# A change to a kernel

A Trainium2 kernel in Tile. Each change is traced through the code before it is run; then its result is given, and at the end why.

## The inputs

From the reference program:

~~~python
D_MODEL = 1024
BATCH = 1
SEQ = 512
DEPTH = 1
GRID_W = 64
HEAD_DIM = 64
N_HEADS_DIL = 8
N_HEADS_NA = 8
WIDTH_DIL = N_HEADS_DIL * HEAD_DIM
WIDTH_NA = N_HEADS_NA * HEAD_DIM
DIL_PATTERNS = ((128, 1), (512, 4), (2048, 16))
QUERY_BLOCK = 64
NA_ROWS_MAX = 8
NA_COLS = 16
T5_BUCKETS = 32
T5_MAX_DISTANCE = 1024
D_FF = 2816
CONV_WIDTH = 3
RMS_EPS = 1e-6
IN_SPLITS = (WIDTH_DIL, WIDTH_DIL, WIDTH_DIL, WIDTH_NA, WIDTH_NA, WIDTH_NA, D_MODEL, D_MODEL)
IN_COLS = sum(IN_SPLITS)
DEPTH_2 = 2
CTX_LEN = 256
N_BRANCH = 3
BRANCH_W = 1024
Q_BLOCK = 128
EPS = 1e-6
ROPE_BASE = 10000.0
NEG_INF = -1e30
MLA_HEADS = 8
MLA_NOPE = 64
MLA_ROPE = 32
MLA_V = 128
MLA_Q_RANK = 384
MLA_KV_RANK = 256
DIFF_HEADS = 8
DIFF_HD = 64
DIFF_V = 2 * DIFF_HD
SWA_HEADS = 16
SWA_KV_HEADS = 4
SWA_GROUP = SWA_HEADS // SWA_KV_HEADS
SWA_HD = 64
WINDOW = 128
D_IN = sum(IN_SPLITS_2)
_drawn_inputs = setup_inputs
def setup_inputs(seed=0):
    out = dict(first_inputs(seed))
    for name, value in second_inputs(seed + 1).items():
        if name != "x":
            out[name + "_2"] = value
    return out
def setup_inputs(seed=0):
    import zlib
    import numpy as np
    out = dict(_drawn_inputs(seed))
    spreads = {}
    factors = {'g_mix': 8.0,
     'g_ffn': 3.898,
     'conv_b': 8.0,
     'g_final': 2.714,
     'b_mod_2': 5.188,
     'norm_g_2': 5.635,
     'mla_q_norm_2': 8.0,
     'mla_kv_norm_2': 8.0,
     'diff_lq1_2': 2.911,
     'diff_lk1_2': 8.0,
     'diff_lk2_2': 6.283,
     'diff_subln_2': 8.0,
     'swa_sink_2': 8.0,
     'final_norm_2': 2.865}
    for name, (base, spread) in spreads.items():
        noise = np.random.default_rng([zlib.crc32(name.encode()), seed]).standard_normal(out[name].shape)
        drawn = base * np.exp(spread * noise) if base else spread * noise
        out[name] = __import__('jax').numpy.asarray(drawn.astype(out[name].dtype))
    for name, factor in factors.items():
        out[name] = (out[name] * factor).astype(out[name].dtype)
    return out
~~~

## The kernel

This version passes the check below. Parts that the changes do not touch are left out, as marked.

~~~python
import math
from contextlib import ExitStack
import numpy as np
import concourse.bass as bass
import concourse.tile as tile
from concourse import mybir
F32 = mybir.dt.float32
F32R = mybir.dt.float32r
I32 = mybir.dt.int32
AF = mybir.ActivationFunctionType
ALU = mybir.AluOpType
AX = mybir.AxisListType
PSUM = bass.MemoryType.PSUM
DRAM = bass.MemoryType.DRAM
P = 128
D = 1024
S = 512
C = 256
KD = D // P
# ... lines 20 to 22 left out
EPS = 1e-6
# ... lines 24 to 31 left out
def _units():
# ... lines 33 to 35 left out
    def vhalves(name, key, layer, c0):
        add(name, 2048, lambda i: _cols(i[key][layer], _r(c0, c0 + 256)))
# ... lines 38 to 44 left out
    for g in range(4):
        grp(f"qn{g}", "w_in", 0, _r(1536 + g * P, 1536 + g * P + P))
        grp(f"kn{g}", "w_in", 0, _r(2048 + g * P, 2048 + g * P + P))
# ... lines 48 to 64 left out
    for l in range(2):
# ... lines 66 to 78 left out
        for g in range(4):
            def uq(i, l=l, g=g):
# ... lines 81 to 84 left out
            for e in range(2):
                add(f"uq{l}_{2 * g + e}", 384, lambda i, e=e, uq=uq: uq(i)[e])
# ... lines 87 to 102 left out
        for j in range(KD):
            rows = _y_rows(2)[j * P:j * P + P]
            grp(f"sq{l}_{j}", "w_in_2", l, o_sq + rows)
# ... lines 106 to 118 left out
def _vec_layout():
    lay, off = {}, 0
    for name, n in (("c", 8), ("b_ada", 48), ("g_mix", 8), ("g_ffn", 8), ("g_final", 8), ("c_2", 8), ("c_ctx_2", 8), ("b_mod_2", 48), ("norm_g_2", 16),
                    ("mla_q_norm_2", 6), ("mla_kv_norm_2", 4), ("diff_subln_2", 2), ("final_norm_2", 8)):
# ... lines 123 to 132 left out
def _consts():
# ... lines 134 to 136 left out
    mult = (np.abs(d) <= 64).astype(int) + ((np.abs(d) <= 256) & (d % 4 == 0)) + (d % 16 == 0)
# ... lines 138 to 148 left out
        st = np.clip(cq - 8, 0, 48)
# ... lines 150 to 160 left out
    one = np.ones((64, S), np.float32)
# ... lines 162 to 165 left out
    cm = np.ones((P, 2), np.float32)
# ... lines 167 to 196 left out
    a["lqk"] = np.stack([i["diff_lq1_2"], i["diff_lk1_2"], i["diff_lq2_2"], i["diff_lk2_2"]], 1).reshape(2, 256)
    a["sink"] = np.ascontiguousarray(i["swa_sink_2"])
    a.update(_consts())
    return a
class Weight:
    def __init__(self, prog, name):
        self.p, (self.off, self.n), self.parts = prog, prog.U[name], {}
    def cols(self, c, n):
        part = c // 512
        if part not in self.parts:
            self.parts[part] = self.load(part * 512, min(512, self.n - part * 512))
        hi, lo = self.parts[part]
        c -= part * 512
        return hi[:, c:c + n], lo[:, c:c + n]
    def load(self, c, n):
        p, nc = self.p, self.p.nc
        raw = p.t(p.wp, [P, 512], F32, "wraw", 3)
        nc.sync.dma_start(raw[:, :n], bass.AP(tensor=p.A["wst"].tensor, offset=self.off + c * P, ap=[[n, P], [1, n]]))
        if p.spare:
            p.spare -= 1
            hi = p.t(p.vp, [P, 512], F32R, "pth", p.npt)
            lo = p.t(p.vp, [P, 512], F32R, "ptl", p.npt)
        else:
            hi = p.t(p.wp, [P, 512], F32R, "whi", 5)
            lo = p.t(p.wp, [P, 512], F32R, "wlo", 5)
        nc.scalar.activation(hi[:, :n], raw[:, :n], AF.Copy)
        p.lo.tensor_tensor(lo[:, :n], raw[:, :n], hi[:, :n].bitcast(F32), op=ALU.subtract)
        return hi, lo
class Prog:
    def __init__(self, tc, A, out, stage=None):
        self.tc, self.nc, self.A, self.out, self.stage = tc, tc.nc, A, out, stage
        self.n = 0
        off, self.U = 0, {}
        for name, w, _ in _units():
            self.U[name] = (off, w)
            off += w * P
        self.lay, self.nvec = _vec_layout()
        self.bg, self.ahead, self.late = [], {}, []
        self.wide, self.turn = False, 0
        self.cur = None
        self.banks = dict(mm=3, t=1, pv=1, s=3)
        self.lo = self.nc.vector
        self.spare = 0
    def t(self, pool, shape, dt, tag, bufs=1):
        self.n += 1
        return pool.tile(shape, dt, tag=tag, name=f"{tag}_{self.n}", bufs=bufs)
    def ps(self, tag):
        if tag == "mm" and self.wide:
            self.turn += 1
            tag = ("mm", "s")[self.turn % 2]
        return self.t(self.pp, [P, 512], F32, tag, self.banks[tag])
    def page(self):
        return self.t(self.hlp, [P, 2, self.T], F32R, "hl", self.nhl)
    def f3(self):
        return self.t(self.fp, [P, self.T], F32, "f3", self.nf3)
    def p_(self):
        return self.t(self.fp, [P, self.T], F32, "p", self.np_)
    def st(self):
        return self.t(self.fp, [P, S], F32, "st", self.nst)
    def v(self, name, j=0, n=1):
        o, _ = self.lay[name]
        return self.vec[:, o + j:o + j + n]
    def w(self, name):
        return self.ahead.pop(name, None) or Weight(self, name)
    def load_ahead(self, names):
        for name in names:
            self.ahead[name] = Weight(self, name)
            self.ahead[name].cols(0, P)
    def mm3(self, ps, wh, wl, xh, xl, first, last):
        mm = self.nc.tensor.matmul
        mm(ps, wh, xh, start=first, stop=False)
        mm(ps, wl, xh, start=False, stop=False)
        mm(ps, wh, xl, start=False, stop=last)
    def proj(self, name, x, evac, kn=KD, m=P, ctx=False, k0=0, off=0, back=False, ranges=None):
        wt = self.w(name) if isinstance(name, str) else name
        for c0, n in ranges or ((0, S), (S, C))[:2 if ctx else 1][::-1 if back else 1]:
            ps = self.ps("mm")[:m, :n]
            cs = slice(c0, c0 + n)
            for k in range(kn):
                wh, wl = wt.cols(off + k * m, m)
                xh, xl = x[k0 + k] if isinstance(x[k0 + k], tuple) else (x[k0 + k][:, 0], x[k0 + k][:, 1])
                self.mm3(ps, wh, wl, xh[:, cs], xl[:, cs], k == 0, k == kn - 1)
                if k < kn - 1:
                    yield 3 * n * 0.424
            evac(ps, cs)
            yield 3 * n * 0.424
    def v_natural(self, name, x, evac, pairs, kn=KD):
        wt = self.w(name)
        for tks in pairs:
            ps = self.ps("mm")
            for half, tk in enumerate(tks):
                ts = slice(tk * P, tk * P + P)
                o = ps[:, half * 256:half * 256 + 256]
                for k in range(kn):
                    wh, wl = wt.cols(k * 256, 256)
                    xh, xl = x[k][:, 0, ts], x[k][:, 1, ts]
                    mm = self.nc.tensor.matmul
                    mm(o, xh, wh, start=k == 0, stop=False)
                    mm(o, xh, wl, start=False, stop=False)
                    mm(o, xl, wh, start=False, stop=k == kn - 1)
                    if half == 0 or k < kn - 1:
                        yield 3 * 109
            evac(tks, ps)
            yield 3 * 109
    def split(self, dst_h, dst_l, src, scale=None):
        nc = self.nc
        if scale is None:
            nc.scalar.activation(dst_h, src, AF.Copy)
            nc.vector.tensor_tensor(dst_l, src, dst_h.bitcast(F32), op=ALU.subtract)
        else:
            nc.scalar.activation(dst_h, src, AF.Copy, scale=scale)
            nc.vector.scalar_tensor_tensor(dst_l, src, scale, dst_h.bitcast(F32), op0=ALU.mult, op1=ALU.subtract)
    def split_page(self, pg, src, cs, rows=slice(0, P), scale=None):
        self.split(pg[rows, 0, cs], pg[rows, 1, cs], src, scale)
# ... lines 311 to 314 left out
    def run_pairs(self, gens, n=2):
        for i in range(0, len(gens), n):
            pair = gens[i:i + n]
            while pair:
                for g in list(pair):
                    if next(g, None) is None:
                        pair.remove(g)
    def fill(self, ns, *queues):
        while ns > 0:
            if self.cur is None:
                q = next((q for q in queues if q and (not isinstance(q[0], tuple) or q[0][0]())), None)
                if q is None:
# ... lines 327 to 333 left out
    def attend(self, heads, opt, opt_ns):
        nu = sum(len(h[2]) for h in heads)
        pend = None
        for i, (_, _, units) in enumerate(heads):
            mand = heads[i + 1][0]() if i + 1 < len(heads) else []
            mns = heads[i + 1][1] if i + 1 < len(heads) else 0
            for s_, v_ in units:
# ... lines 341 to 353 left out
                for g in late:
                    if next(g, 0) is None:
                        self.late.append(g)
            self.finish(mand)
        for _ in pend():
            self.fill(2000, opt)
        while self.late:
            self.late = [g for g in self.late if next(g, 0) is None]
# ... lines 362 to 366 left out
    def silu_row(self, name):
        nc = self.nc
        src = self.t(self.mp, [P, D], F32, "srow" + name)
        nc.sync.dma_start(src, bass.AP(tensor=self.A[name].tensor, offset=0, ap=[[0, P], [1, D]]))
        th = self.t(self.mp, [P, D], F32, "mraw", self.nraw)
        nc.scalar.activation(th, src, AF.Tanh, scale=0.5)
        nc.vector.scalar_tensor_tensor(src, th, 1.0, src, op0=ALU.add, op1=ALU.mult)
        return src
    def modvec(self, key, row, svecs, bias, outs, post=None, raws=None, pin=False):
# ... lines 376 to 383 left out
        for j in range(KD):
# ... lines 385 to 397 left out
            yield
# ... lines 399 to 401 left out
                self.bg.pop(0)
            else:
                n -= 1
    def drain(self):
        while self.bg:
            self.tick()
    def mod1(self, s, post=None, raws=None):
        return self.modvec("w_ada", s * D, [self.sc1], self.v("b_ada", 8 * s, 8), [self.ada[s]], post, raws)
    def mod2(self, l, s):
        nc = self.nc
        res = [self.t(self.cp, [P, 8], F32, f"mod{l}{v}{s}") for v in range(2)]
        def post(v, o):
            if s == 1:
                self.gain(res[v], "norm_g_2", o, 8 * l)
            elif s == 2:
                nc.vector.tensor_scalar(out=res[v][:, o], in0=res[v][:, o], scalar1=0.25, scalar2=None, op0=ALU.mult)
            if o.stop == KD:
                self.mods[l][v].append(res[v])
        return self.modvec("w_mod", (3 * l + s) * D, self.sc2, self.v("b_mod_2", 24 * l + 8 * s, 8), res, post, pin=True)
    def gain(self, sc, g, o=slice(0, 8), g0=0):
        self.nc.vector.scalar_tensor_tensor(sc[:, o], sc[:, o], 1.0, self.v(g, g0, 8)[:, o], op0=ALU.add, op1=ALU.mult)
    def sumsq(self, acc, x, tmp, scale=1.0, eng=None):
        nc = self.nc
        sq = tmp()[:, :x.shape[-1]]
        nc.scalar.activation(sq, x, AF.Square, scale=scale)
        if acc is None:
            return sq
        (eng or nc.vector).tensor_tensor(acc, acc, sq, op=ALU.add)
        return acc
    def sumsqs(self, xs, tmp):
        acc = None
        for x in xs:
            acc = self.sumsq(acc, x, tmp)
        return acc
    def tok_sum(self, acc, tag="t"):
        n = acc.shape[-1]
        ps = self.ps(tag)
        for t in range(n // P):
            self.nc.tensor.matmul(ps[:, t:t + 1], acc[:, t * P:t * P + P], self.ones[:, 0:1], start=True, stop=True)
        return ps[:, :n // P]
    def rstd(self, src, dim, src2=None, eps=None):
        nc = self.nc
        n = src.shape[-1]
        rt = self.t(self.sp, [P, 24], F32, "rstd", 3)
        v, r, q = rt[:, 0:n], rt[:, 8:8 + n], rt[:, 16:16 + n]
        if eps is None:
            nc.vector.tensor_scalar(out=v, in0=src, scalar1=1.0 / dim, scalar2=EPS, op0=ALU.mult, op1=ALU.add)
        else:
            nc.vector.scalar_tensor_tensor(v, src, 1.0 / dim, eps, op0=ALU.mult, op1=ALU.add)
        if src2 is not None:
            nc.vector.tensor_scalar(out=v, in0=v, scalar1=EPS, scalar2=None, op0=ALU.mult)
            nc.vector.scalar_tensor_tensor(v, src2, 1.0 / dim, v, op0=ALU.mult, op1=ALU.add)
        nc.vector.tensor_scalar(out=r.bitcast(I32), in0=v.bitcast(I32), scalar1=-0.5, scalar2=float(0x5f3759df),
                                op0=ALU.mult, op1=ALU.add)
        for _ in range(3):
            nc.vector.scalar_tensor_tensor(q, r, -0.5, v, op0=ALU.mult, op1=ALU.mult)
            nc.vector.tensor_tensor(q, q, r, op=ALU.mult)
            nc.vector.scalar_tensor_tensor(r, q, 1.5, r, op0=ALU.add, op1=ALU.mult)
        return r
    def bcast(self, r, tag="s"):
        n = r.shape[-1]
        ps = self.ps(tag)
        for t in range(n):
            self.nc.tensor.matmul(ps[:, t * P:t * P + P], r[:, t:t + 1].to_broadcast([P, P]), self.ident,
                                  start=True, stop=True)
        return ps[:, :n * P]
    def norm_tail(self, gens, xs, acc, ranges, tmp):
        rbs, r = [], None
        for i, (c0, n) in enumerate(ranges):
            cs = slice(c0, c0 + n)
            for k in range(KD):
                for g in gens:
                    next(g)
                if i and k == KD // 2:
                    rbs.append(self.bcast(r, "s"))
            for x in xs:
                self.sumsq(acc[:, cs], x[:, cs], tmp)
            r = self.rstd(self.tok_sum(acc[:, cs]), D)
        return rbs + [self.bcast(r, "s")]
    def modulate(self, x, rb, gs, shift, h, l, tmp):
        nc = self.nc
        y = tmp()[:, :x.shape[-1]]
        nc.vector.scalar_tensor_tensor(y, x, gs, rb, op0=ALU.mult, op1=ALU.mult)
        nc.scalar.activation(h, y, AF.Identity, bias=shift)
        nc.vector.scalar_tensor_tensor(l, y, shift, h.bitcast(F32), op0=ALU.add, op1=ALU.subtract)
    def small(self):
        return self.t(self.sp, [P, 16], F32, "m", 8)
    def scale_rows(self, p, r):
        if self.eng_norm == "act":
            self.nc.scalar.activation(p, p, AF.Copy, scale=r)
        else:
            self.nc.vector.tensor_scalar(out=p, in0=p, scalar1=r, scalar2=None, op0=ALU.mult)
    def biased_softmax(self, s, bias, n):
# ... lines 495 to 500 left out
        nc.vector.reciprocal(m[:, 2:3], m[:, 1:2])
        self.scale_rows(p, m[:, 2:3])
        return p
    def values(self, pv, pp, chunks, stat):
        mm = self.nc.tensor.matmul
# ... lines 506 to 514 left out
        def turn(grp):
            tp = self.ps("t")
            for o, _, ts, cols, _ in grp:
                for i, t in enumerate(ts):
                    self.nc.tensor.transpose(tp[:, o + i * P:o + i * P + P], pp[t][:, cols[i]:cols[i] + P], self.ident)
# ... lines 520 to 526 left out
        yield
        for i, grp in enumerate(grps):
            ph, pl = parts[i]
            for x_, wide in ((ph, True), (pl, False)):
                for o, w, ts, _, key in grp:
                    dst = pv[:, ts[0] * P:ts[0] * P + w]
                    first = i == 0 and o == 0 and wide
                    last = i == len(grps) - 1 and o == grp[-1][0] and not wide
                    for sv in stat(key)[:2 if wide else 1]:
                        mm(dst, sv, x_[:, o:o + w], start=first, stop=last)
# ... lines 537 to 539 left out
            if i < len(grps) - 1:
                yield
    def fold_pair(self, pv, par, y, view=lambda a: a):
        nc = self.nc
        keep, move = (slice(0, 64), slice(64, P)) if par == 0 else (slice(64, P), slice(0, 64))
        nc.scalar.activation(view(y[keep]), view(pv[move]), AF.Copy)
        nc.vector.tensor_tensor(view(y[keep]), view(pv[keep]), view(y[keep]), op=ALU.add)
    def v_pairs(self, v, ps):
        nc = self.nc
        src = ps.rearrange("p (a b d) -> p a b d", a=2, b=2)
        vv = v.rearrange("p (a e d) -> p a e d", a=2, e=4)
        hi = vv[:, :, 0:4:3, :]
        nc.scalar.activation(hi, src, AF.Copy)
        nc.vector.tensor_tensor(vv[:, :, 1:3, :], src, hi.bitcast(F32), op=ALU.subtract)
    def vtile(self, i):
        return self.t(self.xp, [P, S], F32, f"x{i % KD}").bitcast(F32R)
    def dilated(self, h, line, opt, opt_ns):
        nc = self.nc
        ys, st = [], {}
        def prep(hd):
# ... lines 560 to 562 left out
            q, k, lo = [self.page() for _ in range(3)]
            st["q", g], st["k", g] = q, (k, lo)
            ys.append(self.f3())
            def ev_q(ps, cs):
# ... lines 567 to 570 left out
            gens = [self.proj(f"qd{g}", h, ev_q), self.proj(f"kd{g}", h, ev_k)]
# ... lines 572 to 579 left out
        def unit(hd, qp):
            g, par = hd // 2, hd % 2
            pp = []
            def scores():
# ... lines 584 to 588 left out
                for t in (2 * qp, 2 * qp + 1):
                    s = self.ps("s")
                    ts = slice(t * P, t * P + P)
                    self.products(par, (q, k), [(s, ts, slice(0, S), (True, True))])
                    pp.append(self.biased_softmax(s, b[:, 128 * t:128 * t + 512], 512))
            def values():
                if qp == 0:
                    st["pv"] = self.ps("pv")
                v = st["v", g]
                o = hd % 4 * 128
                yield from self.values(st["pv"][:, 256 * qp:256 * qp + 256], pp, [((0, 1), (c * P, c * P), c) for c in range(4)],
                            lambda c: (v[c][:, o:o + 128],))
                if qp:
                    self.fold_pair(st["pv"][:, ::-1], par, ys[g])
# ... lines 603 to 607 left out
        gens = heads[0][0]()
# ... lines 609 to 614 left out
    def neighbours(self, h, opt, opt_ns):
        nc = self.nc
        ys, st = [], {}
# ... lines 618 to 621 left out
        def prep(hd):
# ... lines 623 to 625 left out
            q, k, lo = [self.page() for _ in range(3)]
# ... lines 627 to 633 left out
            def ev_q(ps, cs):
# ... lines 635 to 648 left out
            return [self.proj(f"qn{g}", h, ev_q),
                    self.proj(f"kn{g}", h, ev_k),
                    self.proj(f"vn{g}", h, ev_v)]
        def unit(hd, qp):
            g, par = hd // 2, hd % 2
            pp = []
            rng = [(max(t - 1, 0), min(t + 2, 4)) for t in (2 * qp, 2 * qp + 1)]
            def scores():
# ... lines 657 to 664 left out
                for i, t in enumerate((2 * qp, 2 * qp + 1)):
                    c0, c1 = rng[i]
                    n = (c1 - c0) * P
                    b0 = {0: 384, 3: 640}.get(t, 0)
                    s = self.ps("s")[:, :n]
                    ts, ks = slice(t * P, t * P + P), slice(c0 * P, c1 * P)
                    self.products(par, (q, k), [(s, ts, ks, (True, True))])
                    pp.append(self.biased_softmax(s, bt[:, b0:b0 + n], n))
            def values():
                if qp == 0:
                    st["pv"] = self.ps("pv")
# ... lines 676 to 679 left out
                yield from self.values(st["pv"][:, 256 * qp:256 * qp + 256], pp, ch, lambda c: (
                    va[c // 2][:, (c % 2) * 256 + par * 128:(c % 2) * 256 + par * 128 + 128],))
                if qp:
                    keep, move = (slice(0, 64), slice(64, P)) if par == 0 else (slice(64, P), slice(0, 64))
                    y, pv = fwd(ys[g]), own(st["pv"])
                    nc.scalar.activation(y[keep], pv[move], AF.Copy)
                    nc.vector.tensor_tensor(y[keep], pv[keep], y[keep], op=ALU.add)
# ... lines 687 to 693 left out
    def mixer1(self):
# ... lines 695 to 698 left out
        with ExitStack() as es:
            pool = lambda name, **kw: es.enter_context(tc.tile_pool(name=name, bufs=1, **kw))
# ... lines 701 to 708 left out
            for hf in range(2):
                cs, ps = slice(hf * 512, hf * 512 + 512), self.ps("mm")
# ... lines 711 to 725 left out
            rb = self.p_()
            nc.scalar.activation(rb, self.bcast(self.rstd(self.tok_sum(acc), D)), AF.Copy)
            ada = self.ada
            turn = [0]
            def raws():
                turn[0] += 1
                if turn[0] % 4:
                    return self.page().bitcast(F32).rearrange("p a n -> p (a n)")
# ... lines 734 to 741 left out
            for k in range(KD):
# ... lines 743 to 748 left out
                (nc.vector if k < 2 else nc.gpsimd).tensor_tensor(x[k], x[k], rb, op=ALU.mult)
# ... lines 750 to 753 left out
            for hf in range(2):
                ps = self.ps("pv")
# ... lines 756 to 762 left out
            def gate(j, b):
# ... lines 764 to 767 left out
                return self.proj(f"{('ga', 'gb')[b]}{j}", h, ev)
# ... lines 769 to 781 left out
            for j in range(KD):
                wt = self.w(f"br{j}")
                tt, gens = [], []
                for b in range(2):
# ... lines 786 to 789 left out
                    gens.append(self.proj(wt, y, ev, kn=4, k0=4 * b, off=512 * b))
# ... lines 791 to 798 left out
            for j in range(KD):
# ... lines 800 to 803 left out
                gens.append(self.proj(f"wo{j}", m, ev, ranges=HALVES if j > 5 else None))
# ... lines 805 to 810 left out
    def ffn(self, x, xq, rbs, h, xd, x_close):
# ... lines 812 to 814 left out
        with ExitStack() as es:
            pool = lambda name, **kw: es.enter_context(tc.tile_pool(name=name, bufs=1, **kw))
# ... lines 817 to 821 left out
            for rb, (c0, n_) in zip(rbs, HALVES):
                cs = slice(c0, c0 + n_)
                for k in range(KD):
                    self.modulate(x[k][:, cs], rb, ada[4][:, k:k + 1], ada[3][:, k:k + 1], h[k][:, 0, cs], h[k][:, 1, cs],
                                  tmp)
            x_close()
            self.mp = es.enter_context(tc.tile_pool(name="mp2", bufs=1, side="right"))
# ... lines 829 to 834 left out
            def by_halves(nm, ev):
                wt, ps = self.w(nm), self.ps("mm")
                for i, (c0, n_) in enumerate(HALVES):
                    cs = slice(c0, c0 + n_)
                    for k in range(KD):
                        self.mm3(ps[:, cs], *wt.cols(k * P, P), h[k][:, 0, cs], h[k][:, 1, cs], i == 0 and k == 0,
                                 i == 1 and k == KD - 1)
                        yield 1
                ev(ps, None)
                yield 1
            def up_proj(nm, cj):
# ... lines 846 to 852 left out
                return u, by_halves(nm, ev) if cj in (0, NFF) else self.proj(nm, h, ev)
            names = [f"{c}{j}" for j in range(NFF) for c in ("uv", "ug")]
            def whole(g, i):
# ... lines 856 to 859 left out
                yield from g
            for j in range(NFF):
# ... lines 862 to 883 left out
                if j == 9:
                    rc = self.rstd(self.tok_sum(acc), D)
                if j == 11:
                    rb = self.t(up, [P, C], F32, "rc")
                    nc.scalar.activation(rb, self.bcast(rc), AF.Copy)
                    rc = rb
            self.wide = False
            gens, xs, xos = [], [], {}
            for j in range(KD):
                x = h[j][:, 1, :S].bitcast(F32)
                def down(j=j, x=x):
# ... lines 895 to 900 left out
                    for i, ns in enumerate(self.proj(f"dn{j}", a, ev, kn=NFF)):
# ... lines 902 to 905 left out
                        yield ns
# ... lines 907 to 923 left out
            t1 = self.t(self.sp, [P, 4], F32, "t1")
            nc.vector.tensor_copy(t1, self.tok_sum(s1))
            rb = self.bcast(self.rstd(t1, D, self.tok_sum(s2)))
            for k in range(KD):
                self.modulate(xs[k], rb, gg[:, k:k + 1], sh[:, k:k + 1], h[k][:, 0, :S], h[k][:, 1, :S], tmp)
            self.rx = self.t(self.cp, [P, 4], F32, "rx")
            nc.vector.tensor_copy(self.rx, self.rstd(t1, D))
    def v_wide(self, name, x, pgs, kn):
# ... lines 932 to 938 left out
        return self.v_natural(name, x, ev, ((0, 1), (3, 4), (2, 5)), kn)
# ... lines 940 to 944 left out
    def put_q(self, pg, src, cs, scale):
        nc = self.nc
        for r, o, c in ((slice(0, 64), slice(64, P), 0), (slice(64, P), slice(0, 64), 1)):
            hi = pg[r, c, cs]
            nc.scalar.activation(hi, src[r], AF.Copy, scale=scale)
            nc.vector.scalar_tensor_tensor(pg[o, c, cs], src[r], scale, hi.bitcast(F32), op0=ALU.mult,
# ... lines 951 to 957 left out
    def products(self, qs, ks, jobs):
        mm = self.nc.tensor.matmul
        if ks is None:
            q, k = qs
            for ps, q_, k_, st in jobs:
                mm(ps, q[:, 0, q_], k[:, 0, k_], start=True, stop=False)
                mm(ps, q[:, 0, q_], k[:, 1, k_], start=False, stop=False)
                mm(ps, q[:, 1, q_], k[:, 0, k_], start=False, stop=True)
            return
        par, (q, (k, kl)) = qs, ks
        for ps, q_, k_, st in jobs:
            mm(ps, q[:, par, q_], k[:, par, k_], start=st[0], stop=False)
        for ps, q_, k_, st in jobs:
            mm(ps, q[:, par, q_], kl[:, par, k_], start=False, stop=st[1])
    def scores(self, qs, ks, lat, q0):
        a = [self.ps("s") for _ in range(2 if lat else 0)]
        c = self.ps("s")
        tl = [slice(q0 + t * P, q0 + t * P + P) for t in range(2)]
# ... lines 976 to 987 left out
        ps = []
# ... lines 989 to 1001 left out
    def gates(self, l, r, h, ctx, ys, done):
        nc = self.nc
        tg = [self.t(self.dp, [P, S + C], F32, f"tg{l}{r}{j}") for j in range(KD)]
        def gm(j):
# ... lines 1006 to 1009 left out
            return self.proj(f"gm{l}{r}_{j}", h, ev, ctx=ctx)
        def zz(j):
# ... lines 1012 to 1016 left out
            return (lambda: j in done), self.proj(f"z{l}{r}_{j}", h, ev, ctx=ctx)
        return [gm(j) for j in range(KD)] + [zz(j) for j in range(KD)], tg
    def merge(self, l, r, ys, tg, ctx, acc):
# ... lines 1020 to 1022 left out
        for j, y in enumerate(ys):
            if j % 2 == 0:
                pg = self.page()
# ... lines 1026 to 1029 left out
        for j in range(KD):
# ... lines 1031 to 1037 left out
            self.run_all([self.proj(f"br{l}{r}_{j}", yp, ev, ctx=ctx)])
# ... lines 1039 to 1047 left out
    def mla(self, l, h, ctx):
# ... lines 1049 to 1051 left out
        ys, done, st = [], set(), {}
        opt, tg = self.gates(l, 0, h, ctx, ys, done)
        opt_ns = 16 * 5200 * (1.5 if ctx else 1)
        lat, gens = [], []
        for nm, ng, tc_ in (("qc", 3, ctx), ("kvc", 2, True)):
            xs = [self.f3() for _ in range(ng)]
            gens += [self.proj(f"{nm}{l}_{i}", h, lambda ps, cs, x=xs[i]: nc.scalar.activation(x[:, cs], ps, AF.Copy),
# ... lines 1059 to 1064 left out
            tt = self.t(self.vp, [P, S], F32, "tab", 2)
            nc.sync.dma_start(tt, self.A["rope_m"][e])
            tab.append(tt)
        kt = [self.page() for _ in range(2)]
        kr = self.f3()
        def ev(ps, cs):
            if cs.start == 0:
                a = self.st()
                nc.vector.tensor_tensor(a[:64], ps, tab[1][:64], op=ALU.mult)
                nc.scalar.activation(kr[:32, cs], a[32:64], AF.Copy)
                nc.vector.tensor_tensor(kr[:32, cs], kr[:32, cs], a[:32], op=ALU.add)
            else:
                nc.scalar.activation(kr[:32, cs], ps[:32], AF.Copy)
        self.run_all([self.proj(f"kr{l}", h, ev, m=64, ctx=True)])
        nrm = []
        for xs, ng, g, tc_ in ((lat[0], 3, "mla_q_norm_2", ctx), (lat[1], 2, "mla_kv_norm_2", True)):
            nn = n if tc_ else S
            r = self.rstd(self.tok_sum(self.sumsqs([x[:, :nn] for x in xs], self.p_)), ng * P)
            if ng == 3:
                nc.vector.tensor_scalar(out=r, in0=r, scalar1=96.0 ** -0.5, scalar2=None, op0=ALU.mult)
            pgs = [self.page() for _ in range(ng)]
            for c0, c1 in ((0, S), (S, n))[:2 if tc_ else 1]:
                rb = self.bcast(r[:, c0 // P:c1 // P])
                for i in range(ng):
                    gc = self.v(g, ng * l + i)
                    x = xs[i][:, c0:c1]
                    nc.vector.tensor_tensor(x, x, rb, op=ALU.mult)
                    nc.scalar.activation(pgs[i][:, 0, c0:c1], x, AF.Copy, scale=gc)
                    nc.vector.scalar_tensor_tensor(pgs[i][:, 1, c0:c1], x, gc, pgs[i][:, 0, c0:c1].bitcast(F32),
                                                   op0=ALU.mult, op1=ALU.subtract)
            nrm.append(pgs)
        qn, kvn = nrm
        krp = self.page()
        self.split_page(krp, kr[:32], slice(0, n), rows=slice(0, 32))
        for pg, o in ((kt[0], 64), (kt[0], 96), (kt[1], 0), (kt[1], 32)):
            nc.sync.dma_start(pg[o:o + 32].bitcast(F32), krp[:32].bitcast(F32))
        head_ns = 16 * 5200 * (1.5 if ctx else 1) * 0.15
        self.fill(head_ns, opt)
        def prep(j):
            g, e = j // 2, j % 2
            gens = []
            if e == 0:
                def ev_k(ps, cs):
                    self.split_page(kt[0], ps[:64], cs, rows=slice(0, 64))
                    self.split_page(krp, ps[64:], cs, rows=slice(64, P))
                gens.append(self.proj(f"uk{l}_{g}", kvn, ev_k, kn=2, ctx=True))
                st["v", g] = [self.page() for _ in range(2)]
                gens.append(self.v_wide(f"ux{l}_{g}", kvn, st["v", g], 2))
            q = st["q", j] = self.page()
            ys.append(self.f3())
            def ev_q(ps, cs):
                a = self.st()[:, :ps.shape[-1]]
                if cs.start == 0:
                    nc.vector.tensor_tensor(a, ps, tab[e], op=ALU.mult)
                else:
                    nc.scalar.activation(a, ps, AF.Copy, scale=self.cmask[:, e:e + 1])
                self.split_page(q, a, cs)
            gens.append(self.proj(f"uq{l}_{j}", qn, ev_q, kn=3, ctx=ctx))
            if e:
                nc.gpsimd.tensor_copy(kt[1][64:], krp[64:])
            return gens
        def unit(j, q0, lt):
            e = j % 2
            pp = []
            def scores():
                p, s, r = self.exps(*self.scores((st["q", j], kt[e]), None, lt, q0))
                nc.vector.reciprocal(r, s)
                k0 = 0 if lt else S
                for t in range(2):
                    self.scale_rows(p[t][:, k0:], r[:, t:t + 1])
                pp.extend(p)
            def values():
                if q0 in (0, S):
                    st["pv"] = self.ps("pv")
                yield from self.values(st["pv"][:, q0 % S:q0 % S + 256], pp, self.all_chunks(lt),
                            self.stat_wide(st["v", j // 2], e * P))
                if q0 in (256, S):
                    c0, c1 = (0, S) if lt else (S, n)
                    nc.scalar.activation(ys[j][:, c0:c1], st["pv"][:, :c1 - c0], AF.Copy)
                    if q0 == (S if ctx else 256):
                        done.add(j)
            return scores, values
        heads = [(lambda j=j: prep(j), (8900 if j % 2 else 8900), [unit(j, *q) for q in self.qpairs(ctx)])
                 for j in range(KD)]
        self.run_pairs(heads[0][0]())
        yield
        self.attend(heads, opt, opt_ns - head_ns)
        yield ys, opt, tg
    def rope64(self, put, name, h, tab, ctx):
        nc = self.nc
        def ev(ps, cs):
            if cs.start:
                put(ps, cs)
                return
            a, b = self.st(), self.st()
            nc.scalar.activation(a, ps, AF.Copy)
            for q in range(4):
                nc.sync.dma_start(b[32 * q:32 * q + 32], a[32 * (q ^ 1):32 * (q ^ 1) + 32])
            nc.gpsimd.tensor_tensor(a, a, tab[0], op=ALU.mult)
            nc.vector.tensor_tensor(b, b, tab[1], op=ALU.mult)
            nc.vector.tensor_tensor(a, a, b, op=ALU.add)
            put(a, cs)
        return self.proj(name, h, ev, ctx=ctx)
    def rope_q(self, pg, name, h, tab, ctx):
        return self.rope64(lambda a, cs: self.put_q(pg, a, cs, 0.125), name, h, tab, ctx)
    def rope_k(self, pg, lo, name, h, tab):
        yield from self.rope64(lambda a, cs: self.split(pg[:, 0, cs], lo[:, 0, cs], a), name, h, tab, True)
        self.stack_k((pg, lo), S + C)
    def rope_tab(self):
        tab = []
        for e in range(2):
            tt = self.t(self.vp, [P, S], F32, "tab", 2)
            self.nc.sync.dma_start(tt, self.A["rope_h"][e])
            tab.append(tt)
        return tab
    def diff(self, l, h, ctx):
        nc = self.nc
        n = S + C
        self.eng_norm = "act"
        ys, done, st = [], set(), {}
        opt, tg = self.gates(l, 1, h, ctx, ys, done)
        tab = self.rope_tab()
        li = 0.8 - 0.6 * math.exp(-0.3 * l)
        lq = self.p_()
        nc.sync.dma_start(lq[:, 0:256], bass.AP(tensor=self.A["lqk"].tensor, offset=l * 256, ap=[[0, P], [1, 256]]))
        lm = self.t(self.cp, [P, 4], F32, f"lam{l}")
        lv = lq[:, 0:256].rearrange("p (a b d) -> p a b d", a=2, b=2)
        pr = lq[:, 256:384].rearrange("p (a d) -> p a d", a=2)
        nc.vector.tensor_tensor(pr, lv[:, :, 0], lv[:, :, 1], op=ALU.mult)
        nc.vector.tensor_reduce(out=lm[:, 0:2], in_=pr, axis=AX.X, op=ALU.add)
        nc.scalar.activation(lm[:, 0:2], lm[:, 0:2], AF.Exp)
        nc.vector.tensor_tensor(lm[:, 2:3], lm[:, 1:2], lm[:, 0:1], op=ALU.subtract)
        nc.vector.tensor_scalar(out=lm[:, 2:3], in0=lm[:, 2:3], scalar1=-li, scalar2=None, op0=ALU.add)
        gd = self.t(self.cp, [P, 2], F32, f"gd{l}")
        nc.vector.tensor_scalar(out=gd[:, 0:1], in0=self.v("diff_subln_2", l), scalar1=1.0 - li, scalar2=None,
                                op0=ALU.mult)
        def prep(j):
            q, k, lo = [self.page() for _ in range(3)]
            st["q", j], st["k", j] = q, (k, lo)
            st["eps", j] = self.t(self.sp, [P, 8], F32, "eps", 3)
            ys.append(self.f3())
            gens = [self.rope_q(q, f"dq{l}_{j}", h, tab, ctx), self.rope_k(k, lo, f"dk{l}_{j}", h, tab)]
            if j % 2 == 0:
                st["v", j // 2] = [self.page() for _ in range(2)]
                gens.append(self.v_wide(f"dv{l}_{j // 2}", h, st["v", j // 2], KD))
            return gens
        def unit(j, q0, lt):
            k0 = 0 if lt else S
            pp = []
            def scores():
                q, k = st["q", j], st["k", j]
                (p0, s0, e), (p1, s1, f) = [self.exps(*self.scores(mp, (q, k), lt, q0)) for mp in range(2)]
                nc.vector.reciprocal(f, s1)
                nc.vector.scalar_tensor_tensor(f, f, lm[:, 2:3], s0, op0=ALU.mult, op1=ALU.mult)
                for t in range(2):
                    nc.vector.scalar_tensor_tensor(p0[t][:, k0:], p1[t][:, k0:], f[:, t:t + 1], p0[t][:, k0:],
                                                   op0=ALU.mult, op1=ALU.add)
                nc.vector.scalar_tensor_tensor(st["eps", j][:, q0 // P:q0 // P + 2], s0, EPS, s0, op0=ALU.mult,
                                               op1=ALU.mult)
                pp.extend(p0)
            def values():
                if q0 in (0, S):
                    st["pv"] = self.ps("pv")
                pv = st["pv"]
                yield from self.values(pv[:, q0 % S:q0 % S + 256], pp, self.all_chunks(lt),
                            self.stat_wide(st["v", j // 2], j % 2 * P))
                if q0 in (256, S):
                    c0, c1 = (0, S) if lt else (S, n)
                    y = ys[j][:, c0:c1]
                    sq = self.st()[:, :c1 - c0]
                    nc.scalar.activation(sq, pv[:, :c1 - c0], AF.Square)
                    nc.scalar.activation(y, pv[:, :c1 - c0], AF.Copy)
                    def norm():
                        ts = self.rstd(self.tok_sum(sq), P, eps=st["eps", j][:, c0 // P:c1 // P])
                        yield
                        rb = self.bcast(ts)
                        nc.vector.scalar_tensor_tensor(y, y, gd[:, 0:1], rb, op0=ALU.mult, op1=ALU.mult)
                        if q0 == (S if ctx else 256):
                            done.add(j)
                        yield
                    self.late.append(norm())
            return scores, values
        f = 1.5 if ctx else 1.0
        heads = [(lambda j=j: prep(j), 5200 * f + 7800 + (0 if j % 2 else 15700),
                  [unit(j, *q) for q in self.qpairs(ctx)]) for j in range(KD)]
        self.run_pairs(heads[0][0]())
        yield
        self.attend(heads, opt, 16 * 5200 * f)
        yield ys, opt, tg
    def swa(self, l, h, ctx):
        nc = self.nc
        n = S + C
        self.eng_norm = "act"
        ys, done, st = [], set(), {}
        opt, tg = self.gates(l, 2, h, ctx, ys, done)
        tab = self.rope_tab()
        sk = self.t(self.cp, [P, 32], F32, f"sink{l}")
        nc.sync.dma_start(sk[:, 0:16], bass.AP(tensor=self.A["sink"].tensor, offset=l * 16, ap=[[0, P], [1, 16]]))
        nc.vector.tensor_scalar(out=sk[:, 16:32], in0=sk[:, 0:16], scalar1=-1.0, scalar2=None, op0=ALU.mult)
        kps = [(self.page(), self.page()) for g in range(2)]
        self.run_pairs([self.rope_k(*kps[g], f"sk{l}_{g}", h, tab) for g in range(2)])
        vpg = [self.page() for _ in range(2)]
        vv = [vpg[tk // 3].rearrange("p a n -> p (a n)")[:, tk % 3 * 512:tk % 3 * 512 + 512] for tk in range(6)]
        def ev_v(tks, ps):
            for i, tk in enumerate(tks):
                self.v_pairs(vv[tk], ps[:, i * 256:i * 256 + 256])
        def prep(j):
            q = st["q", j] = self.page()
            ys.append(self.f3())
            gens = [self.rope_q(q, f"sq{l}_{j}", h, tab, ctx)]
            if j == 0:
                gens.append(self.v_natural(f"sv{l}", h, ev_v, ((0, 1), (2, 3), (4, 5))))
            return gens
        def unit(j, par, q0, lt):
            kk = j // 4
            hd = _swa_heads(j)[par]
            vs = slice(kk * 256 + par * 128, kk * 256 + par * 128 + 128)
            pp = []
            blk = [(max(ti - 1, 0), min(ti + 2, 4)) for ti in (q0 // P, q0 // P + 1)] if lt else []
            def scores():
                q, kp = st["q", j], kps[kk]
                m = self.small()
                ss = [self.ps("s")[:, :(b1 - b0) * P] for b0, b1 in blk]
                cs_ = self.ps("s")
                tl = [slice(q0 + t * P, q0 + t * P + P) for t in range(2)]
                self.products(par, (q, kp), [(s, tl[t], slice(b[0] * P, b[1] * P), (True, True))
                                             for t, (s, b) in enumerate(zip(ss, blk))]
                              + [(cs_[:, t * C:t * C + C], tl[t], slice(S, S + C), (t == 0, t == 1)) for t in range(2)])
                cv = cs_.rearrange("p (t k) -> p t k", t=2)
                pp.extend(self.p_() for _ in range(2))
                for t, (b0, b1) in enumerate(blk):
                    nk = (b1 - b0) * P
                    mo = P if q0 + t == 0 else 0
                    nc.vector.tensor_tensor_reduce(
                        out=pp[t][:, 0:nk], in0=ss[t], in1=self.wmask[:, mo:mo + nk], scale=-1.0, scalar=BIG,
# ... lines 1300 to 1306 left out
                for t in range(2):
                    nc.scalar.activation(pp[t][:, S:], cv[:, t], AF.Exp, bias=m[:, 2 + t:3 + t],
                                         accum_out=m[:, 6 + t:7 + t])
                for t in range(2 if lt else 0):
                    nk = (blk[t][1] - blk[t][0]) * P
                    nc.scalar.activation(pp[t][:, 0:nk], pp[t][:, 0:nk], AF.Exp, bias=m[:, 2 + t:3 + t],
# ... lines 1313 to 1316 left out
                nc.vector.reciprocal(m[:, 10:12], m[:, 6:8])
                for t in range(2):
                    r = m[:, 10 + t:11 + t]
                    if lt:
                        nk = (blk[t][1] - blk[t][0]) * P
                        nc.vector.tensor_scalar(out=pp[t][:, 0:nk], in0=pp[t][:, 0:nk], scalar1=r, scalar2=None,
                                                op0=ALU.mult)
                    self.scale_rows(pp[t][:, S:], r)
            def values():
                if q0 in (0, S):
                    st["pv"] = self.ps("pv")
                pv = st["pv"]
# ... lines 1329 to 1333 left out
                yield from self.values(pv[:, q0 % S:q0 % S + 256], pp, ch, lambda b: (vv[b][:, vs],))
                if q0 in (256, S):
                    c0, c1 = (0, S) if lt else (S, n)
                    self.fold_pair(pv[:, :c1 - c0], par, ys[j][:, c0:c1])
                    if par and q0 == (S if ctx else 256):
# ... lines 1339 to 1344 left out
        yield
        self.attend(heads, opt, 16 * 5200 * f)
        yield ys, opt, tg
    def layer(self, l, h, xd, ctx):
# ... lines 1349 to 1352 left out
        gens = [f(l, h, ctx) for f in fs]
# ... lines 1354 to 1362 left out
        if l == 0:
            rb = self.st()
            nc.scalar.activation(rb, self.bcast(self.rx), AF.Copy)
        ranges = ((0, S), (S, C)) if ctx else HALVES
        xs, gens, acc = [], [], None
        for j in range(KD):
            x = self.f3()
            def out(j=j, x=x):
                nc.sync.dma_start(x[:, 0:S], xd[j])
                if l == 0:
                    nc.vector.scalar_tensor_tensor(x[:, 0:S], x[:, 0:S], self.v("g_final", j), rb,
# ... lines 1374 to 1379 left out
                yield from self.proj(f"wp{l}_{j}", m, ev, ctx=ctx, ranges=ranges if j > 5 else None)
# ... lines 1381 to 1387 left out
    def block2(self, h, xd):
# ... lines 1389 to 1392 left out
        with ExitStack() as es:
            pool = lambda name, **kw: es.enter_context(tc.tile_pool(name=name, bufs=1, **kw))
            self.hlp, self.fp, self.vp = pool("hl2"), pool("f2"), pool("v2")
            self.spare = 2
            for l in range(2):
# ... lines 1398 to 1404 left out
                if l == 0:
                    h = [self.hpage(k) for k in range(KD)]
                    for v, (rb, (c0, n_)) in enumerate(norms):
                        cs = slice(c0, c0 + n_)
                        sh, sc, _ = self.mods[1][v]
                        for k in range(KD):
                            self.modulate(xs[k][:, cs], rb, sc[:, k:k + 1], sh[:, k:k + 1],
# ... lines 1412 to 1414 left out
                else:
                    for rb, (c0, n_) in norms:
                        cs = slice(c0, c0 + n_)
                        for k in range(KD):
                            nc.vector.scalar_tensor_tensor(xs[k][:, cs], xs[k][:, cs], self.v("final_norm_2", k), rb,
                                                           op0=ALU.mult, op1=ALU.mult)
                            nc.sync.dma_start(self.out[k][:, cs], xs[k][:, cs])
    def run(self):
        nc, tc, A = self.nc, self.tc, self.A
        with ExitStack() as es:
            pool = lambda name, **kw: es.enter_context(tc.tile_pool(name=name, bufs=1, **kw))
            self.cp, self.sp, self.wp = pool("cp"), pool("sp"), pool("wp")
            self.pp = pool("pp", space=PSUM)
# ... lines 1428 to 1431 left out
            self.ones = self.t(self.cp, [P, 2], F32, "ones")
            nc.vector.memset(self.ones, 1.0)
# ... lines 1434 to 1440 left out
            self.xp, self.mp = [e.enter_context(tc.tile_pool(name=nm, bufs=1, side="right"))
# ... lines 1442 to 1469 left out
~~~

## The check

Each version is built for the chip and then run in the instruction-level simulator with its race detector on. The run must end, and the outputs must be finite and agree with the reference within bounds. A version can fail by a data race, a semaphore race, a deadlock, NaN or inf, wrong values, a read of memory that it has not written, or a refusal by the build. The simulator fills memory that was never written with NaN and refuses most reads of bytes that still belong to an earlier tile. Tile gives a tile its slot at its first write; tiles of one tag take their slots in the order in which the code first writes them, while other ready work may be reordered; a deadlock over slots is found when the kernel is built. The race detector takes semaphore waits and drains, with what follows from them, as order. Queue order serves between TensorE's matmuls and transposes, except in the row-tile case below; on another engine it does not order a compute instruction's write after an earlier compute instruction's read, whatever the distance. It also counts as data races, when nothing orders them, two engines on one PSUM bank and 32-partition quadrant, reads included; two matmuls from different row tiles of one tiling mode into one bank and quadrant; and two Pool instructions in which different Q7 cores both read or both write the same 16 partitions, the cores being counted from each operand's start partition. A wait on an engine's compute instruction covers its earlier compute instructions. Most reads of SBUF or PSUM bytes last written under another tensor's name are refused, padding included.

## Change 1, to the kernel above

~~~diff
--- before.py
+++ after.py
@@ -439,15 +439,12 @@
         for t in range(n // P):
             self.nc.tensor.matmul(ps[:, t:t + 1], acc[:, t * P:t * P + P], self.ones[:, 0:1], start=True, stop=True)
         return ps[:, :n // P]
-    def rstd(self, src, dim, src2=None, eps=None):
+    def rstd(self, src, dim, src2=None):
         nc = self.nc
         n = src.shape[-1]
         rt = self.t(self.sp, [P, 24], F32, "rstd", 3)
         v, r, q = rt[:, 0:n], rt[:, 8:8 + n], rt[:, 16:16 + n]
-        if eps is None:
-            nc.vector.tensor_scalar(out=v, in0=src, scalar1=1.0 / dim, scalar2=EPS, op0=ALU.mult, op1=ALU.add)
-        else:
-            nc.vector.scalar_tensor_tensor(v, src, 1.0 / dim, eps, op0=ALU.mult, op1=ALU.add)
+        nc.vector.tensor_scalar(out=v, in0=src, scalar1=1.0 / dim, scalar2=EPS, op0=ALU.mult, op1=ALU.add)
         if src2 is not None:
             nc.vector.tensor_scalar(out=v, in0=v, scalar1=EPS, scalar2=None, op0=ALU.mult)
             nc.vector.scalar_tensor_tensor(v, src2, 1.0 / dim, v, op0=ALU.mult, op1=ALU.add)
@@ -1196,12 +1193,11 @@
         nc.vector.tensor_tensor(lm[:, 2:3], lm[:, 1:2], lm[:, 0:1], op=ALU.subtract)
         nc.vector.tensor_scalar(out=lm[:, 2:3], in0=lm[:, 2:3], scalar1=-li, scalar2=None, op0=ALU.add)
         gd = self.t(self.cp, [P, 2], F32, f"gd{l}")
-        nc.vector.tensor_scalar(out=gd[:, 0:1], in0=self.v("diff_subln_2", l), scalar1=1.0 - li, scalar2=None,
-                                op0=ALU.mult)
+        nc.vector.tensor_scalar(out=gd[:, 0:1], in0=self.v("diff_subln_2", l), scalar1=(1.0 - li) * P ** 0.5,
+                                scalar2=None, op0=ALU.mult)
         def prep(j):
             q, k, lo = [self.page() for _ in range(3)]
             st["q", j], st["k", j] = q, (k, lo)
-            st["eps", j] = self.t(self.sp, [P, 8], F32, "eps", 3)
             ys.append(self.f3())
             gens = [self.rope_q(q, f"dq{l}_{j}", h, tab, ctx), self.rope_k(k, lo, f"dk{l}_{j}", h, tab)]
             if j % 2 == 0:
@@ -1214,13 +1210,14 @@
             def scores():
                 q, k = st["q", j], st["k", j]
                 (p0, s0, e), (p1, s1, f) = [self.exps(*self.scores(mp, (q, k), lt, q0)) for mp in range(2)]
+                nc.vector.reciprocal(e, s0)
+                for t in range(2):
+                    self.scale_rows(p0[t][:, k0:], e[:, t:t + 1])
                 nc.vector.reciprocal(f, s1)
-                nc.vector.scalar_tensor_tensor(f, f, lm[:, 2:3], s0, op0=ALU.mult, op1=ALU.mult)
+                nc.vector.tensor_scalar(out=f, in0=f, scalar1=lm[:, 2:3], scalar2=None, op0=ALU.mult)
                 for t in range(2):
                     nc.vector.scalar_tensor_tensor(p0[t][:, k0:], p1[t][:, k0:], f[:, t:t + 1], p0[t][:, k0:],
                                                    op0=ALU.mult, op1=ALU.add)
-                nc.vector.scalar_tensor_tensor(st["eps", j][:, q0 // P:q0 // P + 2], s0, EPS, s0, op0=ALU.mult,
-                                               op1=ALU.mult)
                 pp.extend(p0)
             def values():
                 if q0 in (0, S):
@@ -1235,10 +1232,10 @@
                     nc.scalar.activation(sq, pv[:, :c1 - c0], AF.Square)
                     nc.scalar.activation(y, pv[:, :c1 - c0], AF.Copy)
                     def norm():
-                        ts = self.rstd(self.tok_sum(sq), P, eps=st["eps", j][:, c0 // P:c1 // P])
-                        yield
-                        rb = self.bcast(ts)
-                        nc.vector.scalar_tensor_tensor(y, y, gd[:, 0:1], rb, op0=ALU.mult, op1=ALU.mult)
+                        ss = self.ps("s")[:, :c1 - c0]
+                        nc.tensor.matmul(ss, self.ones[:, 0:1].to_broadcast([P, P]), sq, start=True, stop=True)
+                        nc.gpsimd.tensor_scalar(out=sq, in0=ss, scalar1=P * EPS, scalar2=-0.5, op0=ALU.add, op1=ALU.pow)
+                        nc.vector.scalar_tensor_tensor(y, y, gd[:, 0:1], sq, op0=ALU.mult, op1=ALU.mult)
                         if q0 == (S if ctx else 256):
                             done.add(j)
                         yield
~~~

### Trace

1. The diff, hunk by hunk.
 - `rstd`: the parameter `eps=None` and its branch go. The `tensor_scalar` with `scalar2=EPS` always runs on `v`, a slice of tag "rstd" (3 slots).
 - `diff`, `gd`: the scalar becomes `(1.0 - li) * P ** 0.5`. It writes `gd[:, 0:1]`, the same tile in pool `cp`.
 - `prep`: the tile of tag "eps" in pool `sp` (3 slots, [P, 8]) goes.
 - `scores`: adds `reciprocal(e, s0)` and two `scale_rows` on `p0[t][:, k0:]`; the `f` product loses its `s0` factor; the write to `st["eps", j]` goes.
 - `norm`: `tok_sum`, `rstd`, the first `yield` and `bcast` go. In their place come a PSUM tile `ss` of tag "s", one matmul of a broadcast `ones` column against `sq`, a `nc.gpsimd.tensor_scalar` from `ss` to `sq`, and the final product reading `sq`.

2. `rstd` callers. Does any other call pass `eps=`? The printed ones are `self.rstd(self.tok_sum(acc), D)`, `self.rstd(t1, D, self.tok_sum(s2))`, `self.rstd(t1, D)`, the `mla` call with `ng * P`, and the `norm_tail` call. None names `eps`, and the third positional argument is still `src2`. Its body is unchanged for those calls. The only printed `eps=` caller was inside `norm`, which is rewritten. This closes with the new signature `def rstd(self, src, dim, src2=None)`.

3. The value of the norm. Before, attention rows were left unnormalised by s0. With O the normalised output, pv = s0·O, so the statistic was mean(pv²) + EPS·s0², and pv times its inverse root equals O/sqrt(mean(O²) + EPS). After the change p0 is divided by s0, so pv = O directly. The new factor is (sum(O²) + P·EPS)^-0.5. Multiplying by sqrt(P) gives (sum/P + EPS)^-0.5. With P = 128, sqrt(P) = 11.31 sits in `gd`, used only in this product in the printed lines. For l = 0, li = 0.2 and `gd` gets 0.8·11.31 times the gain. The algebra agrees.

4. The softmax difference in `scores`. Old: p0 + p1·(lm·s0/s1). New: p0/s0 + p1·(lm/s1), the old value divided by s0. `f` after the reciprocal is 1/s1, and `tensor_scalar` with `scalar1=lm[:, 2:3]` gives lm/s1. That scalar is a [P, 1] fp32 pointer, legal on the Vector engine. `lm[:, 2:3]` is written before any unit runs by the `tensor_scalar` with `scalar1=-li`. The value is right.

5. `e` as an output of `reciprocal`. `(p0, s0, e), (p1, s1, f)` come from two `exps` calls. Is `e` a distinct slice from what `s0` needs later? `mla` unpacks `p, s, r = self.exps(...)` and then runs `nc.vector.reciprocal(r, s)`, so the third item is a legal destination for the reciprocal of the second. The body of `exps` is in left-out lines, so its slot details are not checked further. After `reciprocal(e, s0)` nothing in `scores` reads `s0` again, because both later readers were deleted.

6. `scale_rows` in `diff`. `self.eng_norm = "act"`, set at the head of `diff`, gives `activation(p, p, AF.Copy, scale=r)`, in place on SBUF fp32, with `r = e[:, t:t + 1]`. ScalarE writes p0 and VectorE then reads it in the `scalar_tensor_tensor`. This is a dependency across engines on tracked tiles, and Tile produces the semaphores. If another setting of `eng_norm` were live in an interleaved generator, the other branch computes the same product on VectorE. For context queries `k0 = S`, so the slice is [512:768], within the part the old combination also read and wrote. Closed by `k0 = 0 if lt else S`.

7. The removed "eps" tile. Its writers were in `scores` and its reader in `norm`; both are gone, and so is the allocation. No printed line still reads `st["eps", j]`. Its Tile-made waits go with it, and pool `sp` shrinks.

8. The new matmul. `self.ones` is [P, 2] F32, set by `nc.vector.memset(self.ones, 1.0)`. `to_broadcast([P, P])` on its column gives a stationary operand of 128 columns, the form `bcast` already builds from `r[:, t:t + 1]`. The moving operand `sq` is [128, 512] for the latent case and [128, 256] for context. 512 fp32 outputs are 2048 bytes, exactly one bank. Every output partition holds the sum of `sq` over the 128 partitions, which is the wanted per-token sum already broadcast. `start=True` covers the single matmul, so no stale bits enter.

9. Slots of tag "s". `banks` gives `s=3`, and `mm=3, t=1, pv=1` complete the 8 banks. Old `norm` took one "t" bank and later one "s" bank; new `norm` takes one "s" bank, written by the matmul at once and released after its single reader. Could this stop the schedule? The first write depends only on `sq`, produced by ScalarE from `pv`, and on a free "s" slot, whose earlier holders are read by softmax work issued before it. The printed lines show no cycle.

10. The generator's stepping. With one `yield` fewer, `next(g, 0)` runs the whole body and returns None, so `self.late.append(g)` keeps it, and the next step exhausts it and returns 0. `done.add(j)` follows the product that writes `y`, so the gate consumer in `zz` still follows that write in code.

11. The new Pool instruction: `nc.gpsimd.tensor_scalar(out=sq, in0=ss, scalar1=P * EPS, scalar2=-0.5, op0=ALU.add, op1=ALU.pow)`. Where does `in0` live? `ss = self.ps("s")[:, :c1 - c0]`; `ps` returns `self.t(self.pp, [P, 512], F32, tag, self.banks[tag])`; and `run` makes `self.pp = pool("pp", space=PSUM)`. So `in0` is a PSUM operand of a GpSimd instruction. The Trainium skill's PSUM page states that GpSimd has no PSUM read or write port and that a GpSimd op with a PSUM operand fails the back end's verifier.

12. Might Tile move the instruction to another engine? Only `nc.any` operations have their engine chosen; this one names `nc.gpsimd`. Is the line reached? `units` of `diff` run for every j, and when `q0 in (256, S)` the value stage appends `norm()` to `self.late`, drained by `while self.late`. With j = 0, q0 = 256, c0 = 0, c1 = 512, the instruction is created during tracing. No branch guards it. The fault is in the program on every schedule.

13. The remaining consumer. `scalar_tensor_tensor(y, y, gd[:, 0:1], sq, ...)` reads two SBUF tensors, both starting at partition 0, so there is no quadrant conflict. Writing `sq` in place of its old contents after the matmul read it is a tracked write after read. Nothing else is wrong there.

14. Weighing. The arithmetic, shapes, bank use and generator order hold in the printed lines. The one fault is the GpSimd read of `ss` in PSUM, certain on every schedule and met while the kernel is being built, before any simulated value. The forecast is a refusal by the build.

Verdict before the run: the build refuses it (chance of passing: 2 in 100).

### Result

The version was refused by the build.

~~~text
AssertionError: tensor_scalar on nc.gpsimd: op0=add and op1=pow must each be one of bypass, add, subtract, mult, max, min, is_equal, is_gt, is_ge, is_le, is_lt, the Pool engine's TENSOR_SCALAR op set (neuron-cc: NCC_IXCG966 "Instruction engine check failed (Pool)"; a bit-vector op pair is a Vector-engine-only form there, NCC_IBIR766). not_equal and the bit-vector ops run on nc.vector.tensor_scalar; divide, pow, mod and abs_max on neither engine's tensor_scalar
  line 1353, in layer: ys, opt, tg = next(g)
  line 1249, in diff: self.attend(heads, opt, 16 * 5200 * f)
  line 355, in attend: if next(g, 0) is None:
  line 1237, in norm: nc.gpsimd.tensor_scalar(out=sq, in0=ss, scalar1=P * EPS, scalar2=-0.5, op0=ALU.add, op1=ALU.pow)
~~~

## Trying a fix

The message refuses op0=add with op1=pow on `nc.gpsimd`: pow is outside the Pool engine's TENSOR_SCALAR set, and neither engine's `tensor_scalar` has it. Step 11 found the same line at fault, but for its PSUM operand; the op check fired first. `attend` steps `norm()` at line 355, and line 1237, set in by change 1, asks for (ss + P * EPS)^-0.5 in one Pool instruction. Moving that line to `nc.vector` would cure only the read of `ss`. A repair has to supply the inverse root from supported operations, and an engine that reads PSUM. VectorE can add P * EPS into `sq`; ScalarE can then form exp(-0.5 * ln(sq)) in place. Newton steps at this width would want another scratch tile, whose slot count is unprinted. No other printed line uses pow or gives Pool a PSUM operand.

~~~diff
--- before.py
+++ after.py
@@ -1235,5 +1235,7 @@
                         ss = self.ps("s")[:, :c1 - c0]
                         nc.tensor.matmul(ss, self.ones[:, 0:1].to_broadcast([P, P]), sq, start=True, stop=True)
-                        nc.gpsimd.tensor_scalar(out=sq, in0=ss, scalar1=P * EPS, scalar2=-0.5, op0=ALU.add, op1=ALU.pow)
+                        nc.vector.tensor_scalar(out=sq, in0=ss, scalar1=P * EPS, scalar2=None, op0=ALU.add)
+                        nc.scalar.activation(sq, sq, AF.Ln)
+                        nc.scalar.activation(sq, sq, AF.Exp, scale=-0.5)
                         nc.vector.scalar_tensor_tensor(y, y, gd[:, 0:1], sq, op0=ALU.mult, op1=ALU.mult)
                         if q0 == (S if ctx else 256):
~~~

VectorE may read `ss` and supports add; Ln and Exp are ScalarE functions, and the input of Ln stays at or above 1.28e-4, so the logarithm is finite. No tile is added, and `ss` is released after one read. In-place steps on `sq` are tracked by Tile. The risks left are the accuracy of the two table functions against unprinted bounds, and a slot or timing fault of the new "s" tile that the refusal hid. Both look small. Chance of passing: 80 in 100.

The patched version passed the check.

The run confirms that the patched version builds and ends without a race or slot fault, with outputs within bounds; it was not run on a chip. The patch cures the fault: no pow remains, and VectorE reads `ss`. It keeps the one-matmul broadcast and the normalised rows, and gives up the Pool placement: one VectorE and two ScalarE instructions replace it. The error of `AF.Ln` and `AF.Exp` alone was not measured.

## Why change 1 failed

The deciding rule comes from the message: each op of a Pool `tensor_scalar` must be in the engine's op list. `op0` is in it and `op1` is not, and naming `nc.vector` would not make the pair legal. The assertion is raised when `norm` creates the instruction, before any data moves.

The same line has a second fault, which the message does not speak of: `ss` lies in PSUM, and the Trainium skill's PSUM page says that GpSimd cannot access PSUM.

Before the change, `norm` took the inverse root from `rstd`, whose add, mult and bit-level start run on `nc.vector`, and VectorE read the PSUM tile of `bcast`. No Pool instruction and no power op stood on these lines.

On a chip. The build refuses this version, so no program exists and nothing reaches a chip.

The trace in hindsight. The outcome was reached by a cause other than the reported one. Step 11 picked the right instruction but judged only where `in0` lives and never tested `op1=ALU.pow`.

Step 14 is false: "The one fault is the GpSimd read of `ss` in PSUM". The line has two faults, and the message names `pow`. The PSUM fault rests on the skill page; the build stopped at the op check, so a refusal for the operand was not seen. The patched version has neither.

The algebra of steps 3 and 4 and the slots of step 9 hold in the patched version's run, which keeps those lines. Step 5 leaned on the left-out body of `exps`; that run shows no fault from it.

To carry over. When a change puts a `tensor_scalar` on `nc.gpsimd`, check each op against the Pool engine's op list as well as each operand's memory. In this case `pow` was outside the list and `in0` was in PSUM.
